# Forward pass of a hybrid recurrent, pooling and attention transformer, 512 tokens

A Trainium2 kernel in Tile, and a series of changes to it. Each change is traced through the code, then its result is given.

`Program` first records every step and the order of the weight pieces; `K.emit` then issues the steps in that order under `tc.manual_schedule()`. Weights stream through three `raw` tiles; each piece is split into a high part `h`, copied by ScalarE, and a low part `lo`, subtracted by VectorE, in the six-slot tags `wh` and `wl`. Each product with a streamed weight piece is three matmuls (high-high, high-low, low-high) into one of eight `ps` banks, and the `evac` of the last unit that adds to a bank empties it. `self.open` counts the pieces taken by units not yet evacuated, and `take` limits its split-ahead by it. `attention` interleaves scoring, normalising, transposing and weighting with projection units, and starts the first four output-projection units early through `ready`, to be finished by `rest`.

## The inputs

The reference program's inputs, by name, type and shape:

~~~text
x: float32 [1, 512, 1024]
norm_mix: float32 [1, 1024]
w_in: float32 [1, 1024, 8192]
b_gate: float32 [1, 3072]
w_pool: float32 [1, 4, 256, 256]
pool_scale: float32 [1, 1024]
conv_w: float32 [1, 4, 1024]
conv_b: float32 [1, 1024]
w_rg: float32 [1, 16, 64, 64]
b_rg: float32 [1, 1024]
w_ig: float32 [1, 16, 64, 64]
b_ig: float32 [1, 1024]
lru_lambda: float32 [1, 1024]
q_norm: float32 [1, 128]
k_norm: float32 [1, 128]
w_branch: float32 [1, 3, 1024, 1024]
w_out: float32 [1, 1024, 1024]
norm_ffn: float32 [1, 1024]
w_ffn_gate: float32 [1, 1024, 2816]
w_ffn_up: float32 [1, 1024, 2816]
w_ffn_down: float32 [1, 2816, 1024]
rel_bias_2: float32 [32, 20]
even_norm1_2: float32 [1, 1024]
even_w_in_2: float32 [1, 1024, 3072]
diff_lambda_2: float32 [1, 4, 64]
diff_subln_2: float32 [1, 128]
even_w_out_2: float32 [1, 1024, 1024]
odd_norm1_2: float32 [1, 1024]
odd_w_in_2: float32 [1, 1024, 1984]
mla_q_norm_2: float32 [1, 256]
mla_w_uq_2: float32 [1, 256, 768]
mla_kv_norm_2: float32 [1, 128]
mla_w_ukv_2: float32 [1, 128, 1024]
odd_w_out_2: float32 [1, 1024, 1024]
ffn_norm_2: float32 [2, 1024]
ffn_w_in_2: float32 [2, 1024, 5632]
ffn_conv_w_2: float32 [2, 3, 2816]
ffn_conv_b_2: float32 [2, 2816]
ffn_w_out_2: float32 [2, 2816, 1024]
final_norm_2: float32 [1024]
~~~

## The kernel

This version passes the check below. Parts that the changes do not touch are left out, as marked.

~~~python
from contextlib import ExitStack
import numpy as np
import concourse.bass as bass
import concourse.tile as tile
from concourse import mybir
F32 = mybir.dt.float32
F32R = mybir.dt.float32r
BF16 = mybir.dt.bfloat16
AF = mybir.ActivationFunctionType
OP = mybir.AluOpType
PSUM = bass.MemoryType.PSUM
S = 512
D = 1024
FF = 2816
EPS = 1e-6
NEG = -1e30
RL = 640
DMA_MAX = 2048
PARAMS = [
    ("norm_mix", 8), ("b_gate", 24), ("pool_scale", 8), ("conv_w", 32), ("conv_b", 8), ("b_rg", 8),
    ("b_ig", 8), ("lru_lambda", 8), ("q_norm", 1), ("k_norm", 1), ("norm_ffn", 8),
    ("even_norm1_2", 8), ("diff_subln_2", 1), ("odd_norm1_2", 8), ("mla_q_norm_2", 2),
# ... lines 23 to 25 left out
POFF = {}
# ... lines 27 to 30 left out
NPAR = _o
CONSTS = [("ident", 128), ("nones", 128), ("ntri", 128), ("sbmask", 128), ("perm", 128),
          ("invpos", 64), ("cos", 512), ("sin", 512), ("causal", 512)]
COFF = {}
# ... lines 35 to 38 left out
NCON = _o
UQ = {4: (0, 0), 0: (0, 1), 1: (0, 2), 5: (1, 0), 2: (1, 1), 3: (1, 2)}
class Unit:
    def __init__(self, key, xs, evac, mode="cm", share=None, c0=0):
        self.key, self.xs, self.evac, self.mode = key, xs, evac, mode
        self.share, self.c0 = share, c0
        self.w = None
        self.ps = None
        self.next = 0
def tiled(a):
    return a.rearrange("p (t c) -> p t c", c=128)
def flipped(a):
    return tiled(a)[:, :, ::-1]
def col(w, k0, nk, c0, nc):
    return (w, k0, nk, c0, nc)
class Program:
    def __init__(self):
        self.steps = []
        self.keys = []
        self.begun = []
    def fn(self, f):
        self.steps.append(("fn", f))
    def load(self, u):
        if u.share is None:
            self.keys.append(u.key)
    def mm(self, u, ks):
        self.steps.append(("mm", u, list(ks)))
    def ev(self, u):
        self.steps.append(("ev", u))
    def dense(self, u, mid=()):
        self.load(u)
        self.mm(u, range(u.key[2]))
        for f in mid:
            self.fn(f)
        self.ev(u)
    def ready(self, u):
        if u.next == 0 and u not in self.begun:
            self.begun.append(u)
            self.load(u)
        self.steps.append(("ready", u))
    def rest(self, u):
        if u not in self.begun:
            self.load(u)
        self.steps.append(("rest", u))
        self.ev(u)
    def stagger(self, us, late=1):
        for u in us:
            self.load(u)
            self.mm(u, range(u.key[2] - late))
        for u in us:
            self.mm(u, range(u.key[2] - late, u.key[2]))
            self.ev(u)
def groups_of(keys):
    out = []
    for i, key in enumerate(keys):
        n = key[2] * key[4]
        if out and out[-1][1] + n <= DMA_MAX:
            out[-1][0].append(i)
            out[-1][1] += n
        else:
            out.append([[i], n])
    return out
class K:
    def __init__(self, tc, ctx, ap):
        self.tc, self.nc, self.ap = tc, tc.nc, ap
        self.T = {}
        self.n = 0
        self.ctx = ctx
    def pools(self):
        tc, ctx = self.tc, self.ctx
        self.const = ctx.enter_context(tc.tile_pool(name="const", bufs=1))
        self.raw_p = ctx.enter_context(tc.tile_pool(name="raw", bufs=3))
        self.wh_p = ctx.enter_context(tc.tile_pool(name="wh", bufs=6))
        self.slot_p = ctx.enter_context(tc.tile_pool(name="slot", bufs=65))
        self.tiny_p = ctx.enter_context(tc.tile_pool(name="tiny", bufs=16))
        self.dram_p = ctx.enter_context(tc.tile_pool(name="scr", bufs=1, space=bass.MemoryType.DRAM))
        self.ps_p = ctx.enter_context(tc.tile_pool(name="ps", bufs=8, space=PSUM))
        ctx.enter_context(tc.manual_schedule())
    def slot(self, dt=F32):
        self.n += 1
        return self.slot_p.tile([128, 512], dt, tag="slot", name=f"slot{self.n}")
    def tiny(self):
        self.n += 1
        return self.tiny_p.tile([128, 4], F32, tag="tiny", name=f"tiny{self.n}")
    def psum(self):
        self.n += 1
        return self.ps_p.tile([128, 512], F32, tag="ps", name=f"ps{self.n}")
    def par(self, name, i):
        o = POFF[name] + i
        return self.par_t[:, o:o + 1]
    def tables(self):
        self.nc.scalar.preload_act_table_set("natural_log_exp_and_others")
    def plan(self, keys):
        self.keys = keys
        self.groups = groups_of(keys)
        self.offs = []
        o = 0
        for _, n in self.groups:
            self.offs.append(o)
            o += 128 * n
        self.where = {}
        for g, (idx, _) in enumerate(self.groups):
            c = 0
            for i in idx:
                self.where[i] = (g, c)
                c += keys[i][2] * keys[i][4]
        self.next_dma = 0
        self.next_split = 0
        self.next_piece = 0
        self.raw = {}
        self.split = {}
        self.low = []
        self.open = 0
    def issue_dma(self, upto):
        while self.next_dma < min(upto + 1, len(self.groups)):
            g = self.next_dma
            n = self.groups[g][1]
            t = self.raw_p.tile([128, DMA_MAX], F32, tag="raw", name=f"raw{g}")
            src = self.ap["w"][self.offs[g]:self.offs[g] + 128 * n].rearrange("(p n) -> p n", p=128)
            self.nc.sync.dma_start(out=t[:, :n], in_=src)
            self.raw[g] = t
            self.next_dma += 1
    def issue_split(self, upto):
        nc = self.nc
        upto = min(upto, len(self.keys) - 1)
        while self.next_split <= upto:
            i = self.next_split
            g, c = self.where[i]
            self.issue_dma(g)
            n = self.keys[i][2] * self.keys[i][4]
            w = self.raw[g][:, c:c + n]
            h = self.wh_p.tile([128, 1024], F32R, tag="wh", name=f"wh{i}")
            lo = self.wh_p.tile([128, 1024], F32R, tag="wl", name=f"wl{i}")
            nc.scalar.copy(h[:, :n], w)
            self.split[i] = (h, lo)
            self.low.append((lo[:, :n], w, h[:, :n].bitcast(F32), g if self.groups[g][0][-1] == i else None))
            self.next_split += 1
        while len(self.low) > (1 if upto < len(self.keys) - 1 else 0):
            lo, w, h, g = self.low.pop(0)
            nc.vector.tensor_tensor(lo, w, h, op=OP.subtract)
            if g is not None:
                self.issue_dma(g + 3)
    def take(self, key):
        i = self.next_piece
        assert self.keys[i] == key, (self.keys[i], key)
        self.issue_split(i + min(4, 5 - self.open))
        self.open += 1
        self.next_piece += 1
        h, lo = self.split.pop(i)
        nk, n = key[2], key[4]
        return (h[:, :nk * n].rearrange("p (k n) -> p k n", k=nk),
                lo[:, :nk * n].rearrange("p (k n) -> p k n", k=nk))
    def emit(self, prog):
        for st in prog.steps:
            if st[0] == "fn":
                st[1]()
            elif st[0] == "mm":
                self.emit_mm(st[1], st[2])
            elif st[0] == "ready":
                u, have = st[1], st[1].xs()
                k = u.next
                while k < u.key[2] and u.key[1] + k in have:
                    k += 1
                if k > u.next or u.w is None:
                    self.emit_mm(u, range(u.next, k))
                u.next = k
            elif st[0] == "rest":
                self.emit_mm(st[1], range(st[1].next, st[1].key[2]))
            else:
                st[1].evac(st[1].ps)
                st[1].ps = st[1].w = None
                self.open -= st[1].share is None
    def emit_mm(self, u, ks):
        nc = self.nc
        if u.w is None:
            if u.share is None:
                u.w = u.piece = self.take(u.key)
            else:
                u.w = u.share.piece
        wh, wl = u.w
        nk = u.key[2]
        xs = u.xs()
        if u.mode == "cm":
            if u.ps is None:
                u.ps = self.psum()
            for k in ks:
                xh, xl = xs[u.key[1] + k]
                for a, b, f in ((wh, xh, 0), (wh, xl, 1), (wl, xh, 2)):
                    nc.tensor.matmul(u.ps, a[:, k, u.c0:u.c0 + 128], b, start=(k == 0 and f == 0),
                                     stop=(k == nk - 1 and f == 2))
        else:
            first, last, hold = u.mode
            if first:
                hold.extend(self.psum() for _ in range(4))
            u.ps = hold
            for k in ks:
                xh, xl = xs[u.key[1] + k]
                for t in range(4):
                    tt = slice(128 * t, 128 * t + 128)
                    for a, b, f in ((xh, wh, 0), (xh, wl, 1), (xl, wh, 2)):
                        nc.tensor.matmul(hold[t], a[:, tt], b[:, k, :],
                                         start=(first and k == 0 and f == 0),
                                         stop=(last and k == nk - 1 and f == 2))
    def hl_flipped(self, src):
        nc = self.nc
        h, lo = self.slot(F32R), self.slot(F32R)
        nc.scalar.copy(tiled(h), flipped(src))
        nc.vector.tensor_tensor(tiled(lo), flipped(src), tiled(h.bitcast(F32)), op=OP.subtract)
        return h, lo
    def hl(self, src, scale=None):
        nc = self.nc
        h, lo = self.slot(F32R), self.slot(F32R)
        if scale is None:
            nc.scalar.copy(h, src)
            nc.vector.tensor_tensor(lo, src, h.bitcast(F32), op=OP.subtract)
        else:
            nc.scalar.activation(h, src, AF.Copy, scale=scale)
            nc.vector.scalar_tensor_tensor(lo, src, scale, h.bitcast(F32), op0=OP.mult, op1=OP.subtract)
        return h, lo
    def norm_begin(self):
        self.T["acc"] = None
        self.T["xg"] = []
    def norm_tile(self, x, g):
        nc = self.nc
        self.T["xg"].append(self.hl(x, g))
        sq = self.slot()
        nc.scalar.activation(sq, x, AF.Square)
        if self.T["acc"] is None:
            self.T["acc"] = sq
        else:
            nc.gpsimd.tensor_tensor(sq, sq, self.T["acc"], op=OP.add)
            self.T["acc"] = sq
    def rsqrt(self, ps, out, n):
        self.nc.scalar.activation(out, ps, AF.Ln, scale=-1.0 / n, bias=self.eps[:out.shape[0]])
        self.nc.scalar.activation(out, out, AF.Exp, scale=-0.5)
        return out
    def norm_end(self, tok=False, n=1024, acc="acc", rs="rs"):
        nc = self.nc
        ps = self.psum()
        nc.tensor.matmul(ps, self.nones, self.T[acc], start=True, stop=True)
        self.T[rs] = self.rsqrt(ps, self.slot(), n)
        if tok:
            self.norm_tok(n, acc, rs)
        self.T[acc] = None
    def norm_rs(self):
        self.tables()
        self.norm_end()
    def norm_rs_tok(self):
        self.tables()
        self.norm_end(tok=True)
    def norm_tok(self, n, acc, rs):
        nc = self.nc
        pt = self.psum()
        for t in range(4):
            nc.tensor.matmul(pt[:, 2 * t:2 * t + 2], self.T[acc][:, 128 * t:128 * t + 128],
                             self.nones[:, 0:2], start=True, stop=True)
        rt = self.tiny_p.tile([128, 8], F32, tag="rt", name=f"rt{self.n}")
        self.T[rs + "t"] = self.rsqrt(pt[:, 0:8], rt, n)
    def xg(self):
        return self.T["xg"]
    def mul_rs(self, ps, rs="rs", c=None):
        o = self.slot()
        if c is None:
            self.nc.vector.tensor_tensor(o, ps, self.T[rs], op=OP.mult)
        else:
            self.nc.vector.scalar_tensor_tensor(o, ps, c, self.T[rs], op0=OP.mult, op1=OP.mult)
        return o
    def setup(self):
        nc, ap = self.nc, self.ap
        self.T["x"] = []
        for k in range(8):
# ... lines 310 to 312 left out
            if k == 0:
                self.par_t = self.const.tile([128, NPAR], F32, name="par_t")
# ... lines 315 to 318 left out
        ct = self.const.tile([128, 640], F32, name="ct")
# ... lines 320 to 322 left out
        self.invpos = self.const.tile([128, 64], F32, name="invpos")
        nc.scalar.dma_start(out=self.invpos, in_=ap["con"][:, COFF["invpos"]:COFF["invpos"] + 64])
        self.eps = self.const.tile([128, 1], F32, name="eps")
        nc.vector.memset(self.eps, EPS)
        self.ident_b = self.const.tile([128, 128], BF16, name="ident_b")
        self.mask_b = self.const.tile([128, 128], BF16, name="mask_b")
        nc.gpsimd.tensor_copy(self.ident_b, self.ident)
        nc.gpsimd.tensor_copy(self.mask_b, msk)
    def small_params(self):
        nc = self.nc
        self.small = self.const.tile([128, 12], F32, name="small")
        sm = self.small
        t = self.tiny_p.tile([128, 8], F32, tag="rt", name="sp_t")
# ... lines 336 to 381 left out
    def lru_q(self, k):
        nc = self.nc
        t, i = self.T["lru", k]
        q = self.slot()
        nc.vector.tensor_scalar(q, t, 1.0, None, op0=OP.add)
        nc.vector.reciprocal(q, q)
        nc.gpsimd.tensor_tensor(i, i, q, op=OP.mult)
        self.T["lru", k] = (t, i, q)
    def lru_sqrt(self, k):
        t = self.T["lru", k][0]
        self.nc.scalar.activation(t, t, AF.Sqrt)
    def lru_scan(self, k):
        nc = self.nc
        t, i, q = self.T.pop(("lru", k))
        nc.vector.scalar_tensor_tensor(i, t, 2.0, i, op0=OP.mult, op1=OP.mult)
        nc.vector.tensor_scalar(q, q, 2.0, -1.0, op0=OP.mult, op1=OP.add)
        h = self.slot()
        nc.vector.tensor_tensor_scan(h, q, i, 0.0, op0=OP.mult, op1=OP.add)
        self.T.setdefault("yl", {})[k] = self.hl(h)
    def pool_evac(self, k):
        def f(ps):
# ... lines 403 to 405 left out
            s, d = u, 1
            while d < w:
                n = self.slot()
                nc.vector.tensor_copy(n[:, :d], s[:, :d])
# ... lines 410 to 412 left out
            nc.vector.scalar_tensor_tensor(p[:, w:], s[:, w:], 1.0 / w, u[:, w:],
                                           op0=OP.mult, op1=OP.subtract)
            g = k // 2
            nc.vector.tensor_tensor(p[:, :w], s[:, :w], self.invpos[:, 16 * g:16 * g + w], op=OP.mult)
            nc.vector.tensor_tensor(p[:, :w], p[:, :w], u[:, :w], op=OP.subtract)
            self.T.setdefault("pp", {})[k] = self.hl(p)
        return f
    def pool_mix_unit(self, g, j, first=None):
        def ev(ps):
            self.T.setdefault("yp", {})[2 * g + j] = self.hl(ps, self.par("pool_scale", 2 * g + j))
        return Unit(col(("w_pool", g), 0, 2, 0, 256),
                    lambda: [self.T["pp"][2 * g], self.T["pp"][2 * g + 1]], ev, share=first, c0=128 * j)
    def gate_sigmoid(self, br, d):
        t = self.T["gate", br, d]
        self.nc.scalar.activation(t, t, AF.Sigmoid, bias=self.par("b_gate", 8 * br + d))
    def gate_unit(self, br, d, later=False):
        def ev(ps):
            self.T["gate", br, d] = self.mul_rs(ps)
            if not later:
                self.gate_sigmoid(br, d)
        return Unit(col("w_in", 0, 8, 5120 + 1024 * br + 128 * d, 128), self.xg, ev)
    def branch_unit(self, br, d, y, then=None):
        def ev(ps):
            nc = self.nc
            g = self.T.pop(("gate", br, d))
            nc.vector.tensor_tensor(g, ps, g, op=OP.mult)
            if ("m", d) in self.T:
                nc.gpsimd.tensor_tensor(g, g, self.T["m", d], op=OP.add)
            self.T["m", d] = g
            if then:
                then(d)
        return Unit(col(("w_branch", br), 0, 8, 128 * d, 128), lambda: self.T[y], ev)
    def tok_units(self, w, c0, name, xs, rs="rs", nk=8, step=2):
        hold = []
        us = []
        def ev(last):
            def f(ps):
                if not last:
                    return
                vs = []
                for t in range(4):
                    v = self.slot()
                    self.nc.scalar.activation(v, hold[t], AF.Copy, scale=self.T[rs + "t"][:, 2 * t:2 * t + 1])
                    vs.append(v)
                self.T[name] = vs
                hold.clear()
            return f
        for k in range(0, nk, step):
            last = k + step >= nk
            us.append(Unit(col(w, k, step, c0, 512), xs, ev(last), mode=(k == 0, last, hold)))
        return us
    def sb_unit(self, which, h):
        c0 = 2048 + (1024 if which == "k" else 0) + 128 * h
        def ev(ps):
            q = self.mul_rs(ps)
            sq = self.slot()
            self.nc.scalar.activation(sq, q, AF.Square)
            self.T[which, h] = (q, sq)
        return Unit(col("w_in", 0, 8, c0, 128), self.xg, ev)
    def sb_norm(self, which, h):
        nc = self.nc
        q, sq = self.T[which, h]
        ps = self.psum()
        nc.tensor.matmul(ps, self.nones, sq, start=True, stop=True)
        self.rsqrt(ps, sq, 128)
        g = self.small[:, 8:9] if which == "q" else self.par("k_norm", 0)
        nc.vector.scalar_tensor_tensor(q, q, g, sq, op0=OP.mult, op1=OP.mult)
        self.T[which, h] = q
    PART = {0: (0, 0), 1: (1, 0), 2: (2, 0), 3: (1, 384)}
    PARTN = (512, 512, 256)
# ... lines 483 to 503 left out
    def sb_sums(self, h):
        nc = self.nc
        z, sp = self.T["sb", h]
        for j in (2, 1, 3, 0):
            b, c = self.PART[j]
            for i in range(3, j - 1, -1):
                bi, ci = self.PART[i]
                n = S - 128 * i
                o = c + 128 * (i - j)
                nc.tensor.matmul(z[b][:, o:o + n], self.ntri if i == j else self.nones,
                                 sp[bi][:, ci:ci + n], start=False, stop=True, skip_group_check=True)
        w = []
# ... lines 516 to 521 left out
    def sb_out(self, h):
        nc = self.nc
        w = self.T.pop(("sb", h))
        ps = self.psum()
        v = [x[:, 128 * (h % 4):128 * (h % 4) + 128] for x in self.T["v", h // 4]]
        for j in range(4):
            b, c = self.PART[j]
            n = S - 128 * j
            nc.tensor.matmul(ps[:, 128 * j:], v[j], w[b][:, c:c + n], start=(j == 0), stop=(j == 3))
        self.T.setdefault("ys", {})[h] = self.hl(ps)
    QPART = {3: (0, 0), 2: (1, 0), 0: (1, 384), 1: (2, 0)}
    def bias_tile(self, src):
        b = self.slot()
        t, off = src
        self.nc.sync.dma_start(out=b, in_=bass.AP(tensor=t.tensor, offset=t.offset + off,
                                                  ap=[[1, 128], [1, 512]]))
        return b
    def scores(self, maps):
# ... lines 540 to 542 left out
        for i in (3, 2, 0, 1):
            b, c = self.QPART[i]
            n = 128 * (i + 1)
            np_ = len(maps[0][0])
            for m in range(np_):
                for (prods, _), s in zip(maps, ss):
# ... lines 549 to 563 left out
        for p, mx, sm in out:
            for i in (3, 2, 0, 1):
                b, c = self.QPART[i]
                n = 128 * (i + 1)
                nc.scalar.activation(p[b][:, c:c + n], p[b][:, c:c + n], AF.Exp, bias=mx[:, i:i + 1],
                                     accum_out=sm[:, i:i + 1])
        return [(p, sm) for p, mx, sm in out]
    def normalise(self, p, sm, mix=None):
        nc = self.nc
        nc.vector.reciprocal(sm, sm)
        if mix is not None:
            nc.vector.tensor_scalar(sm, sm, self.nlam, None, op0=OP.mult)
        for i in (3, 2, 0, 1):
            b, c = self.QPART[i]
            n = 128 * (i + 1)
            if mix is None:
                nc.vector.tensor_scalar(p[b][:, c:c + n], p[b][:, c:c + n], sm[:, i:i + 1], None, op0=OP.mult)
            else:
                nc.vector.scalar_tensor_tensor(mix[b][:, c:c + n], p[b][:, c:c + n], sm[:, i:i + 1],
                                               mix[b][:, c:c + n], op0=OP.mult, op1=OP.add)
    def transposed(self, p):
        nc = self.nc
        out = [None] * 3
        for b in (0, 1, 2):
            ps = self.psum()
            for j in range(4):
                bj, cj = self.PART[j]
                if bj != b:
                    continue
                for i in range(j, 4):
                    bi, ci = self.QPART[i]
                    o = cj + 128 * (i - j)
                    nc.tensor.transpose(ps[:, o:o + 128], p[bi][:, ci + 128 * j:ci + 128 * j + 128], self.ident)
            n = self.PARTN[b]
            t = self.slot()
            if b == 1:
                nc.vector.tensor_copy(t[:, :n], ps[:, :n])
            else:
                nc.scalar.copy(t[:, :n], ps[:, :n])
            out[b] = t
        return out
    def value_unit(self, w, c0, name):
        def ev(ps):
            self.T[name] = self.mul_rs(ps)
        return Unit(col(w, 0, 8, c0, 128), self.xg, ev)
    def value_tokens(self, name):
        nc = self.nc
        v = self.T[name]
        ps = self.psum()
        for t in range(4):
            nc.tensor.transpose(ps[:, 128 * t:128 * t + 128], v[:, 128 * t:128 * t + 128], self.ident)
        o = self.slot()
        nc.scalar.copy(o, ps)
        self.T[name] = [o[:, 128 * t:128 * t + 128] for t in range(4)]
    def weighted(self, outs):
        for j in range(4):
            b, c = self.PART[j]
            n = S - 128 * j
            for pt, v, ps in outs:
                self.nc.tensor.matmul(ps[:, 128 * j:], v[j], pt[b][:, c:c + n], start=(j == 0), stop=(j == 3))
    def pair64(self, qn, kn, vn, bias_of, out, a):
        T = self.T
        def sc():
            q, k = T.pop((qn, a)), T.pop((kn, a))
            T[out, "p", a] = self.scores([([(q[r:r + 64], k[r:r + 64])], self.bias_tile(bias_of(2 * a + r // 64)))
                                          for r in (0, 64)])
        def no():
            for p, sm in T[out, "p", a]:
                self.normalise(p, sm)
        def tr():
            T[out, "p", a] = [self.transposed(p) for p, _ in T[out, "p", a]]
        def pv():
            ps = self.psum()
            v = T.pop((vn, a))
            self.weighted([(pt, [x[:, r:r + 64] for x in v], ps[r:r + 64])
                           for r, pt in zip((0, 64), T.pop((out, "p", a)))])
            T.setdefault(out, {})[a] = self.hl_flipped(ps)
        return dict(s=sc, n=no, t=tr, v=pv, need=[(vn, a)])
    def attention(self, prog, items, units, tail):
        n = len(items)
        fin = None
        done = set()
        def unit(us):
            if us:
                x = us.pop(0)
                flush()
                if isinstance(x, Unit):
                    prog.dense(x)
                elif isinstance(x, tuple):
                    prog.dense(x[0])
                    pend.append(x[1])
                else:
                    prog.fn(x)
            elif fresh:
                prog.ready(fresh.pop(0))
            else:
                for u in tail:
                    prog.ready(u)
        pend = []
        fresh = list(tail)
        def flush():
            while pend:
                nm = pend.pop(0)
                prog.fn(lambda nm=nm: self.value_tokens(nm))
        for it in range(n + 1):
            us = list(units[it]) if it < len(units) else []
            prev = items[it - 1] if it else None
            if it < n:
                prog.fn(items[it]["s"])
            flush()
            unit(us)
            if fin:
                prog.fn(fin)
                fin = None
            if prev:
                prog.fn(prev["t"])
            unit(us)
            if it < n:
                prog.fn(items[it]["n"])
            if prev:
                prog.fn(prev["v"])
                fin = prev.get("f")
            while us:
                unit(us)
        for u in tail:
            prog.ready(u)
        if fin:
            prog.fn(fin)
    def out_units(self, w, ys, g, names):
        us = []
        for d in range(8):
            def ev(ps, d=d):
                x = self.T["x"][d]
                self.nc.vector.tensor_tensor(x, ps, x, op=OP.add)
                if d == 0:
                    self.norm_begin()
                self.norm_tile(x, self.par(*g(d)))
            us.append(Unit(col(w, 0, 8, 128 * d, 128), lambda: self.T[ys], ev))
        return us
    def ffn(self, prog, w_gate, w_up, g0, u0, gate_ev, w_down, last, mid=()):
        for c in range(3):
            k0 = 8 * c
            n = min(8, 22 - k0)
            for f in range(k0, k0 + n):
                def gev(ps, f=f):
                    gate_ev(f, ps)
                def uev(ps, f=f):
                    t = self.T.pop(("gate", f))
                    self.nc.vector.tensor_tensor(t, ps, t, op=OP.mult)
                    self.T.setdefault("act", {})[f] = self.hl(t)
                prog.dense(Unit(col(w_gate, 0, 8, g0 + 128 * f, 128), self.xg, gev), mid if f == 0 else [])
                prog.dense(Unit(col(w_up, 0, 8, u0 + 128 * f, 128), self.xg, uev))
            us = []
            for d in range(8):
                def dev(ps, d=d, c=c):
                    x = self.T["x"][d]
                    self.nc.vector.tensor_tensor(x, ps, x, op=OP.add)
                    if c == 2:
                        last(d)
                us.append(Unit(col(w_down, k0, n, 128 * d, 128), lambda: self.T["act"], dev))
            prog.stagger(us[:2])
            for u in us[2:]:
                prog.dense(u)
            def drop(k0=k0, n=n):
                for f in range(k0, k0 + n):
                    self.T["act"].pop(f)
            prog.fn(drop)
    def silu_gate(self, f, ps):
        nc = self.nc
        t = self.mul_rs(ps)
        nc.scalar.activation(t, t, AF.Silu)
        nc.gpsimd.tensor_tensor(t, t, self.T["rs"], op=OP.mult)
        self.T["gate", f] = t
    def gelu_gate(self, layer):
        def ev(f, ps):
            nc = self.nc
            g = self.mul_rs(ps)
            a = self.slot()
            cw = lambda j: self.par("ffn_conv_w_2", 66 * layer + 22 * j + f)
            nc.scalar.activation(a, g, AF.Identity, scale=cw(2), bias=self.par("ffn_conv_b_2", 22 * layer + f))
            for j in (1, 0):
                s = 2 - j
                nc.vector.scalar_tensor_tensor(a[:, s:], g[:, :S - s], cw(j), a[:, s:], op0=OP.mult, op1=OP.add)
            nc.scalar.activation(a, a, AF.Gelu)
            nc.gpsimd.tensor_tensor(a, a, self.T["rs"], op=OP.mult)
            self.T["gate", f] = a
        return ev
    def next_norm(self, name, off=0):
        def last(d):
            if d == 0:
                self.norm_begin()
            self.norm_tile(self.T["x"][d], self.par(name, off + d))
        return last
    def first(self, prog):
        T, nc = self.T, self.nc
        def begin():
            self.norm_begin()
            for k in range(8):
                self.norm_tile(T["x"][k], self.par("norm_mix", k))
            T["x"] = None
        def begin_rs():
            self.tables()
            self.norm_end(tok=True)
            self.small_params()
            self.rel_load()
        prog.fn(self.setup)
        prog.fn(begin)
        for k in range(8):
            prog.dense(Unit(col("w_in", 0, 8, 1024 + 128 * k, 128), self.xg, self.lru_conv(k)),
                       [begin_rs] if k == 0 else [])
            if k == 3:
                prog.fn(self.rel)
# ... lines 776 to 817 left out
        def norms(which, h):
            return lambda: self.sb_norm(which, h)
# ... lines 820 to 830 left out
        for h in range(8):
            prog.fn(lambda h=h: self.sb_scores(h))
            prog.dense(q[h + 2] if h < 6 else g2[2 * (h - 6)])
            if h < 7:
                prog.fn(norms("k", h + 1))
            prog.fn(lambda h=h: self.sb_sums(h))
            prog.dense(k[h + 2] if h < 6 else g2[2 * (h - 6) + 1])
            if h < 6:
                prog.fn(norms("q", h + 2))
            prog.fn(lambda h=h: self.sb_out(h))
        def reload():
            T.pop(("v", 0)), T.pop(("v", 1))
            T["x"] = []
            for kk in range(8):
                x = self.slot()
                nc.sync.dma_start(out=x, in_=self.ap["x"][128 * kk:128 * kk + 128, :])
                T["x"].append(x)
        def split_m(d):
            T.setdefault("mg", {})[d] = self.hl(T.pop(("m", d)))
# ... lines 850 to 856 left out
        prog.fn(reload)
        us = self.out_units("w_out", "mg", lambda d: ("norm_ffn", d), None)
        prog.stagger(us[:2])
        for u in us[2:]:
            prog.dense(u)
        prog.fn(lambda: T.pop("mg"))
        self.ffn(prog, "w_ffn_gate", "w_ffn_up", 0, 0, self.silu_gate, "w_ffn_down",
                 self.next_norm("even_norm1_2"), [self.norm_rs])
    def rel_load(self):
        nc = self.nc
        self.rb = self.const.tile([33, 20], F32, name="rb")
# ... lines 868 to 878 left out
    def rel(self):
        nc = self.nc
        self.R = []
        for a, (h0, h1) in enumerate(((0, 12), (12, 20))):
            n = h1 - h0
            r = self.dram_p.tile([n, RL], F32, name=f"relr{a}")
# ... lines 885 to 892 left out
        e = self.const.tile([128, 4], F32, name="lam")
# ... lines 894 to 896 left out
        nc.scalar.activation(e[:, 0:2], e[:, 0:2], AF.Exp)
        nc.vector.tensor_tensor(e[:, 2:3], e[:, 1:2], e[:, 0:1], op=OP.subtract)
        nc.vector.tensor_scalar(e[:, 2:3], e[:, 2:3], -0.2, None, op0=OP.add)
        self.nlam = e[:, 2:3]
        nc.vector.tensor_scalar(e[:, 3:4], self.par("diff_subln_2", 0), 0.8, None, op0=OP.mult)
        self.subln = e[:, 3:4]
    def chan_unit(self, w, c0, name):
        def ev(ps):
            self.T[name] = self.mul_rs(ps)
        return Unit(col(w, 0, 8, c0, 128), self.xg, ev)
    def query_unit(self, w, c0, name, c):
        def ev(ps):
            o = self.slot()
            self.nc.vector.scalar_tensor_tensor(flipped(o), tiled(ps), c, tiled(self.T["rs"]),
                                                op0=OP.mult, op1=OP.mult)
            self.T[name] = o
        return Unit(col(w, 0, 8, c0, 128), self.xg, ev)
    def even(self, prog):
        T, nc = self.T, self.nc
        w = "even_w_in"
        groups = []
        for i in range(4):
            groups.append([self.query_unit(w, 128 * i, ("qa", i), 0.125),
                           self.chan_unit(w, 512 + 128 * i, ("ka", i)),
                           (self.value_unit(w, 1024 + 128 * i, ("va", i)), ("va", i))])
        for i in range(4):
            groups.append([self.query_unit(w, 1536 + 128 * i, ("qd", i), 0.125),
                           self.chan_unit(w, 2048 + 128 * i, ("kd", i)),
                           (self.value_unit(w, 2560 + 128 * i, ("vd", i)), ("vd", i))])
        prog.dense(groups[0][0], [self.norm_rs])
        prog.dense(groups[0][1])
        prog.dense(groups[0][2][0])
        prog.dense(groups[1][0])
        prog.fn(lambda: self.value_tokens(("va", 0)))
        prog.dense(groups[1][1])
        flat = [u for g in groups for u in g][5:]
        units = [flat[0:3], flat[3:6], flat[6:9], flat[9:12], flat[12:15], flat[15:17], flat[17:19]]
        items = [self.pair64("qa", "ka", "va", lambda h: (self.R[0], RL * h), "o", a) for a in range(4)]
        def diff(h):
            def s():
                b = self.bias_tile((self.R[0], RL * (8 + h)))
                q, k = T.pop(("qd", h)), T.pop(("kd", h))
                T["dp", h] = self.scores([([(q[r:r + 64], k[r:r + 64])], b) for r in (0, 64)])
            def n():
                (p0, s0), (p1, s1) = T["dp", h]
                self.normalise(p0, s0)
                self.normalise(p1, s1, mix=p0)
                T["dp", h] = p0
            def t():
                T["dp", h] = self.transposed(T["dp", h])
            def v():
                ps = self.psum()
                self.weighted([(T.pop(("dp", h)), T.pop(("vd", h)), ps)])
                o, sq = self.slot(), self.slot()
                nc.vector.tensor_copy(tiled(o), flipped(ps))
                nc.scalar.activation(sq, o, AF.Square)
                T["do"] = (o, sq)
            def f():
                o, sq = T.pop("do")
                ps = self.psum()
                nc.tensor.matmul(ps, self.nones, sq, start=True, stop=True)
                self.rsqrt(ps, sq, 128)
                nc.vector.scalar_tensor_tensor(o, o, self.subln, sq, op0=OP.mult, op1=OP.mult)
                T["o"][4 + h] = self.hl(o)
# ... lines 961 to 963 left out
    def finish_mixer(self, prog, w, layer, items, units):
        T = self.T
        us = self.out_units(w, "o", lambda d: ("ffn_norm_2", 8 * layer + d), None)
        self.attention(prog, items, units, us[:4])
        prog.fn(lambda: T.pop("xg"))
        for u in us:
            prog.rest(u)
        prog.fn(lambda: T.pop("o"))
    def odd(self, prog):
# ... lines 973 to 975 left out
        def low_unit(c0, name, i, g):
            def ev(ps):
                c = self.mul_rs(ps)
                T.setdefault(name, []).append(self.hl(c, self.par(g, i)))
                sq = self.slot()
                nc.scalar.activation(sq, c, AF.Square)
                if i:
                    nc.gpsimd.tensor_tensor(sq, sq, T[name + "acc"], op=OP.add)
                T[name + "acc"] = sq
            return Unit(col(w, 0, 8, c0, 128), self.xg, ev)
        def rope(x):
            ps = self.psum()
            nc.tensor.matmul(ps, self.perm, x, start=True, stop=True)
            r = self.slot()
            nc.vector.tensor_tensor(r, ps, T["sin"], op=OP.mult)
            nc.gpsimd.tensor_tensor(x, x, T["cos"], op=OP.mult)
            nc.gpsimd.tensor_tensor(x, x, r, op=OP.add)
            return x
        def kr_ev(ps):
            T["kr"] = self.mul_rs(ps)
            for nm in ("cos", "sin"):
                T[nm] = self.slot()
                nc.sync.dma_start(out=T[nm], in_=self.ap["con"][:, COFF[nm]:COFF[nm] + 512])
            T["causal"] = self.slot()
            nc.sync.dma_start(out=T["causal"], in_=self.ap["con"][:, COFF["causal"]:COFF["causal"] + 512])
# ... lines 1001 to 1005 left out
        def uq(b, first):
            def ev(ps):
                T["uq", b] = self.mul_rs(ps, "rsq", sc)
            return Unit(col("uq", 0, 2, 384 * UQ[b][0], 384), lambda: T["cq"], ev, share=first, c0=128 * UQ[b][1])
        def uk(h, first):
            def ev(ps):
                T["uk", h] = self.mul_rs(ps, "rskv")
            return Unit(col("ukv", 0, 1, 0, 512), lambda: T["ckv"], ev, share=first, c0=128 * h)
        prog.dense(low_unit(1536, "cq", 0, "mla_q_norm_2"), [self.norm_rs])
        prog.dense(low_unit(1664, "cq", 1, "mla_q_norm_2"))
# ... lines 1016 to 1039 left out
            def s():
                T["mp", a] = self.scores([([(T.pop(("uq", 2 * a + e)), T.pop(("uk", 2 * a + e))),
                                            (T["uq", 4 + a][64 * e:64 * e + 64], T["kr"][64 * e:64 * e + 64])],
                                           T["causal"]) for e in range(2)])
            def n():
                for p, sm in T["mp", a]:
                    self.normalise(p, sm)
            def t():
                T["mp", a] = [self.transposed(p) for p, _ in T["mp", a]]
            def v():
                for e, pt in enumerate(T.pop(("mp", a))):
                    h = 2 * a + e
                    ps = self.psum()
                    self.weighted([(pt, [x[:, 128 * h:128 * h + 128] for x in T["vm"]], ps)])
                    T.setdefault("o", {})[4 + h] = self.hl(ps)
# ... lines 1055 to 1061 left out
    def second(self, prog):
# ... lines 1063 to 1067 left out
        def fin(d):
            x = T["x"][d]
            sq = self.slot()
            nc.scalar.activation(sq, x, AF.Square)
            if d:
                nc.gpsimd.tensor_tensor(sq, sq, T["acc"], op=OP.add)
            T["acc"] = sq
        self.ffn(prog, ("ffn_w_in", 1), ("ffn_w_in", 1), FF, 0, self.gelu_gate(1), ("ffn_w_out", 1), fin,
                 [self.norm_rs])
        def end():
            self.norm_end()
            for d in range(8):
                x = T["x"][d]
                nc.vector.scalar_tensor_tensor(x, x, self.par("final_norm_2", d), T["rs"],
                                               op0=OP.mult, op1=OP.mult)
                (nc.sync if d % 2 else nc.scalar).dma_start(out=self.ap["out"][128 * d:128 * d + 128, :], in_=x)
        prog.fn(end)
def build(tc, ap):
    with ExitStack() as ctx:
        k = K(tc, ctx, ap)
        prog = Program()
        k.first(prog)
        k.second(prog)
        k.pools()
        k.plan(prog.keys)
        k.emit(prog)
def all_keys():
    k = K.__new__(K)
    k.T, k.n, k.nc, k.ap = {}, 0, None, None
    prog = Program()
    k.first(prog)
    k.second(prog)
    return prog.keys
def weights(a):
    uq = a["mla_w_uq_2"][0].reshape(256, 4, 192)
# ... lines 1103 to 1121 left out
def stream(a):
    w = weights(a)
    keys = all_keys()
    out = []
    for idx, _ in groups_of(keys):
        parts = []
        for i in idx:
            name, k0, nk, c0, nc = keys[i]
            m = w[name][128 * k0:128 * (k0 + nk), c0:c0 + nc].reshape(nk, 128, nc)
            parts.append(m.transpose(1, 0, 2).reshape(128, nk * nc))
        out.append(np.concatenate(parts, axis=1).reshape(-1))
    return np.concatenate(out)
def bucket(dist):
    n = np.maximum(dist, 0)
    nf = np.maximum(n, 1).astype(np.float32)
    large = 16 + (np.log(nf / np.float32(16)) / np.float32(np.log(1024 / 16)) * np.float32(16)).astype(np.int32)
    return np.where(n < 16, n, np.minimum(large, 31))
def constants():
    c = np.zeros((128, NCON), np.float32)
    def put(name, v):
        c[:, COFF[name]:COFF[name] + v.shape[-1]] = v
# ... lines 1143 to 1148 left out
    for m in range(128):
        perm[m ^ 32, m] = -1.0 if m % 64 < 32 else 1.0
    put("perm", perm)
    pos = np.arange(1, 17, dtype=np.float32)
# ... lines 1153 to 1155 left out
    put("cos", np.tile(np.cos(ang), (4, 1)))
    put("sin", np.tile(np.sin(ang), (4, 1)))
# ... lines 1158 to 1168 left out
def arrays_of(inputs):
    a = {n: np.asarray(v) for n, v in inputs.items()}
    par = np.concatenate([a[n].reshape(c, 128) for n, c in PARAMS]).T
    con, oh = constants()
    return {
        "w": stream(a), "x": np.ascontiguousarray(a["x"][0].T), "par": np.ascontiguousarray(par),
        "con": con, "oh": oh, "w_rg": np.ascontiguousarray(a["w_rg"][0]),
        "w_ig": np.ascontiguousarray(a["w_ig"][0]), "rel_bias": a["rel_bias_2"],
        "diff_lambda": np.ascontiguousarray(a["diff_lambda_2"][0]),
    }
def kernel(**inputs):
# ... lines 1180 to 1183 left out
    for name, v in arrays_of(inputs).items():
        arrays[f"in_{name}"] = v
        ap[name] = nc.dram_tensor(f"in_{name}", v.shape, mybir.dt.from_np(v.dtype), kind="ExternalInput").ap()
    ap["out"] = nc.dram_tensor("out_y", (D, S), F32, kind="ExternalOutput").ap()
# ... lines 1188 to 1192 left out
~~~

## The check

Each version is built for the chip and then run in the instruction-level simulator with its race detector on. The run must end, and the outputs must be finite and agree with the reference within bounds. A version can fail by a data race (a PSUM bank conflict among them), a semaphore race, a deadlock, NaN or inf, wrong values, a read of memory that it has not written, or a refusal by the build. The simulator fills memory that was never written with NaN and refuses most reads of bytes that still belong to an earlier tile. Tile gives a tile its slot at its first write; tiles of one tag take their slots in the order in which the code first writes them, while other ready work may be reordered; a deadlock over slots is found when the kernel is built.

## Change 1, to the kernel above

~~~diff
--- before.py
+++ after.py
@@ -160,8 +160,7 @@
             self.next_dma += 1
     def issue_split(self, upto):
         nc = self.nc
-        upto = min(upto, len(self.keys) - 1)
-        while self.next_split <= upto:
+        while self.next_split < min(upto + 1, len(self.keys)):
             i = self.next_split
             g, c = self.where[i]
             self.issue_dma(g)
@@ -170,19 +169,15 @@
             h = self.wh_p.tile([128, 1024], F32R, tag="wh", name=f"wh{i}")
             lo = self.wh_p.tile([128, 1024], F32R, tag="wl", name=f"wl{i}")
             nc.scalar.copy(h[:, :n], w)
+            nc.vector.tensor_tensor(lo[:, :n], w, h[:, :n].bitcast(F32), op=OP.subtract)
             self.split[i] = (h, lo)
-            self.low.append((lo[:, :n], w, h[:, :n].bitcast(F32), g if self.groups[g][0][-1] == i else None))
             self.next_split += 1
-        while len(self.low) > (1 if upto < len(self.keys) - 1 else 0):
-            lo, w, h, g = self.low.pop(0)
-            nc.vector.tensor_tensor(lo, w, h, op=OP.subtract)
-            if g is not None:
+            if self.groups[g][0][-1] == i:
                 self.issue_dma(g + 3)
     def take(self, key):
         i = self.next_piece
         assert self.keys[i] == key, (self.keys[i], key)
-        self.issue_split(i + min(4, 5 - self.open))
-        self.open += 1
+        self.issue_split(i + 3)
         self.next_piece += 1
         h, lo = self.split.pop(i)
         nk, n = key[2], key[4]
~~~

The change issues each piece's subtract into `lo` right after its copy into `h`, and makes `take` split up to `i + 3` regardless of `self.open`. Two things are to be checked: whether both reads of a `raw` tile are issued before `issue_dma(g + 3)` reuses its slot, and whether pieces held open plus those split ahead never exceed the six `wh` and six `wl` slots.

Every piece in a `raw` tile is read by `nc.scalar.copy(h[:, :n], w)` and by the subtract on the next line. `issue_dma(g + 3)` stands behind both, under `if self.groups[g][0][-1] == i`, so the reads of group g are issued before the three-slot tag wraps to it. That place holds.

In `even`, `units` has seven lists and the last holds `("kd", 3)`. Rounds 7 and 8 therefore find `us` empty and open the four `fresh` units, pieces p to p+3. Their takes split up to p+3, p+4 and p+5, which fills six `wh` slots. The fourth take asks for p+6, a seventh tile.

The six holders serve `us[0]` to `us[5]`, and each needs `T["o"][7]` for its last matmuls. Head 3's `f` makes that through `self.hl(o)`, a ScalarE copy coded after the fourth take. `tc.manual_schedule()` keeps ScalarE's instructions in coded order, so that copy sits behind the one waiting for a slot. The circle is closed, and the `raw` tile feeding p+6 stays held, stopping a later load.

Verdict: it deadlocks.

Result: the version deadlocked.

~~~text
DeadlockException: Deadlock detected!
Tile wh198_8376 (needed by I-8378, InstTensorCopy from kernel.py::171) is waiting for a slot of tag 'wh' of pool 'wh' (bufs=6); all of that tag's slots are held by wh192_7972, wh193_8067, wh194_8128, wh195_8230, wh196_8280, wh197_8323.
Tile raw102_8479 (needed by I-8480, InstDMACopy from kernel.py::158) is waiting for a slot of tag 'raw' of pool 'raw' (bufs=3); all of that tag's slots are held by raw100_8234, raw101_8327, raw99_8071.
If the tiles on a line above must be live at the same time, raise bufs= for their tag or give some of them another tag.
  line 1183, in kernel: with tile.TileContext(nc) as tc:
~~~

## Change 2, to the kernel above

~~~diff
--- before.py
+++ after.py
@@ -670,8 +670,8 @@
             prev = items[it - 1] if it else None
             if it < n:
                 prog.fn(items[it]["s"])
+            unit(us)
             flush()
-            unit(us)
             if fin:
                 prog.fn(fin)
                 fin = None
@@ -680,6 +680,7 @@
             unit(us)
             if it < n:
                 prog.fn(items[it]["n"])
+            flush()
             if prev:
                 prog.fn(prev["v"])
                 fin = prev.get("f")
~~~

The change moves the `flush()` in each round of `attention` from before the first `unit(us)` to after it, and adds another before `prev["v"]`. Two things are to be checked: whether each `value_tokens` runs after its unit's evacuation and before the `v` step that uses its result, and whether the `ps` tile it takes at the new places can get a slot from work already issued.

A tuple in `unit` goes through `prog.dense(x[0])`, which ends in `self.ev(u)`, and only then through `pend.append(x[1])`. Any `flush()` thus places `value_tokens` behind the evacuation that writes `T[name]`. `unit` still flushes before each unit it pops, and the added `flush()` stands directly above `prog.fn(prev["v"])`. Every value whose unit precedes a `v` has therefore become its list of four blocks by that `v`, whatever the lists hold; `pend.pop(0)` keeps it to one conversion.

`value_tokens` fills one `ps` tile with four transposes and empties it at once with `nc.scalar.copy(o, ps)`. `ps` has eight slots. In `attention`, a dense unit's tile is evacuated inside its own steps, and `transposed` copies each bank out as it goes. `scores` returns only `p` and `sm`, and `transposed` feeds `p` to TensorE, which cannot read PSUM, so no later step reads its PSUM. Only opened `tail` units keep a tile until `rest`, and `us[:4]` limits these to four. The other four slots are freed by instructions already issued, so the tile gets its slot at both new places. The output `o` is first written by that copy, after the four transposes, which are the last reads of `v`, so it needs no slot of tag `slot` beyond the one that `v` gives up.

Verdict: it passes the check.

Result: the version passed the check.

## Change 3, to the kernel above

~~~diff
--- before.py
+++ after.py
@@ -148,7 +148,6 @@
         self.raw = {}
         self.split = {}
         self.low = []
-        self.open = 0
     def issue_dma(self, upto):
         while self.next_dma < min(upto + 1, len(self.groups)):
             g = self.next_dma
@@ -181,8 +180,7 @@
     def take(self, key):
         i = self.next_piece
         assert self.keys[i] == key, (self.keys[i], key)
-        self.issue_split(i + min(4, 5 - self.open))
-        self.open += 1
+        self.issue_split(i + 4)
         self.next_piece += 1
         h, lo = self.split.pop(i)
         nk, n = key[2], key[4]
@@ -207,7 +205,6 @@
             else:
                 st[1].evac(st[1].ps)
                 st[1].ps = st[1].w = None
-                self.open -= st[1].share is None
     def emit_mm(self, u, ks):
         nc = self.nc
         if u.w is None:
~~~

The change removes the counter `self.open` and makes `take` split weights up to `i + 4` whatever number of pieces is still in use. Two things are to be checked: whether the pieces held by unfinished units plus those split ahead fit the six slots of `wh` and of `wl`, and whether the subtracts queued in `self.low` are still issued before any matmul that reads their `lo`.

`wh` and `wl` have six slots each. In `even`, `units` has seven lists with `("kd", 3)` in the last, so from round 7 each `unit(us)` opens one `fresh` unit: two in round 7, two in round 8. Let their pieces be p to p+3. The first take splits p to p+4, the second adds p+5, and the third asks for p+6 while p to p+5 fill all six `wh` slots.

Those six serve `us[0]` to `us[5]`, each of which reads its piece up to k = 7 against `T["o"][7]`. Head 3's `f` makes that entry through `self.hl(o)`, coded after round 8's units. `tc.manual_schedule()` keeps ScalarE's instructions in coded order. The copy of p+6 waits for a slot, the slot for those matmuls, and the matmuls for a ScalarE copy behind the first. The `raw` tile of p+6 stays held too.

`self.low` keeps back at most the subtract of piece `upto`; with `upto` at i + 4, piece i's own is issued in time. That order is right, but ScalarE never passes p+6.

Verdict: it deadlocks.

Result: the version deadlocked.

~~~text
DeadlockException: Deadlock detected!
Tile wh198_8326 (needed by I-8328, InstTensorCopy from kernel.py::171) is waiting for a slot of tag 'wh' of pool 'wh' (bufs=6); all of that tag's slots are held by wh192_7916, wh193_7975, wh194_8070, wh195_8131, wh196_8233, wh197_8283.
Tile raw102_8482 (needed by I-8483, InstDMACopy from kernel.py::157) is waiting for a slot of tag 'raw' of pool 'raw' (bufs=3); all of that tag's slots are held by raw100_8237, raw101_8330, raw99_8074.
If the tiles on a line above must be live at the same time, raise bufs= for their tag or give some of them another tag.
  line 1185, in kernel: with tile.TileContext(nc) as tc:
~~~

## Change 4, to the kernel above

~~~diff
--- before.py
+++ after.py
@@ -181,8 +181,7 @@
     def take(self, key):
         i = self.next_piece
         assert self.keys[i] == key, (self.keys[i], key)
-        self.issue_split(i + min(4, 5 - self.open))
-        self.open += 1
+        self.issue_split(i + 4)
         self.next_piece += 1
         h, lo = self.split.pop(i)
         nk, n = key[2], key[4]
~~~

The change makes `take` always split up to `i + 4` and stops incrementing `self.open`, while `emit` still decrements it. Two things are to be checked: whether no remaining code depends on the value of `self.open`, and whether every `wh` and `wl` tile split ahead can get one of six slots without waiting on a unit whose remaining matmuls come later in the program.

`plan` sets `self.open = 0`, and the expression `5 - self.open` in `take` was its only printed reader apart from its own updates. With that gone, `self.open -= st[1].share is None` drives the counter below zero and nothing printed tests it. The first place holds.

`take` for piece i now splits through i + 4. `finish_mixer` passes `us[:4]` as `tail`. `even` has seven lists in `units`, the last with `("kd", 3)`, so two `tail` units open in round 7 and the third at round 8's first `unit(us)`. With pieces p, p+1, p+2 the takes reach p+4, p+5 and p+6. Tiles p to p+5 occupy the six `wh` slots, so p+6 must wait.

p and p+1 belong to units still short of k = 7, and p+2 to p+5 to units with the same need. Their `T["o"][7]` comes from head 3's `f`, whose `self.hl(o)` copy is coded later on ScalarE, whose instructions `tc.manual_schedule()` keeps in coded order. The copy of p+6 blocks that copy, which its slot depends on; the `raw` tile behind p+6 is never released either.

Verdict: it deadlocks.

Result: the version deadlocked.

~~~text
DeadlockException: Deadlock detected!
Tile wh198_8326 (needed by I-8328, InstTensorCopy from kernel.py::172) is waiting for a slot of tag 'wh' of pool 'wh' (bufs=6); all of that tag's slots are held by wh192_7916, wh193_7975, wh194_8070, wh195_8131, wh196_8233, wh197_8283.
Tile raw102_8482 (needed by I-8483, InstDMACopy from kernel.py::158) is waiting for a slot of tag 'raw' of pool 'raw' (bufs=3); all of that tag's slots are held by raw100_8237, raw101_8330, raw99_8074.
If the tiles on a line above must be live at the same time, raise bufs= for their tag or give some of them another tag.
  line 1187, in kernel: with tile.TileContext(nc) as tc:
~~~
